# A change to a kernel

A Trainium2 kernel in raw Bass. Each change is traced through the code before it is run; then its result is given, and at the end why.

## The inputs

From the reference program:

~~~python
D_MODEL = 1024
BATCH = 1
SEQ = 256
DEPTH = 2
MEM_LEN = 256
EPS = 1e-6
SB_HEADS = 8
SB_HEAD_DIM = 64
SB_WIDTH = SB_HEADS * SB_HEAD_DIM
SB_BLOCK = 128
GLA_HEADS = 4
GLA_DK = 64
GLA_DV = 128
GLA_KW = GLA_HEADS * GLA_DK
GLA_VW = GLA_HEADS * GLA_DV
GLA_GATE_RANK = 16
GLA_GATE_TAU = 16.0
GLA_CHUNK = 64
CA_HEADS = 4
CA_HEAD_DIM = 128
CA_WIDTH = CA_HEADS * CA_HEAD_DIM
N_BRANCH = 3
IN_SPLITS = (SB_WIDTH, SB_WIDTH, SB_WIDTH, GLA_KW, GLA_KW, GLA_VW, GLA_GATE_RANK, GLA_VW, CA_WIDTH, N_BRANCH * D_MODEL)
IN_WIDTH = 3 * SB_WIDTH + 2 * GLA_KW + 2 * GLA_VW + GLA_GATE_RANK + CA_WIDTH + N_BRANCH * D_MODEL
D_FF = 2816
N_EXPERTS = 8
TOP_K = 2
D_FF_EXPERT = 3584
N_DENSE = (DEPTH + 1) // 2
N_MOE = DEPTH // 2
kernel_name = 'hybrid_sb_gla_memxattn_moe_trunk'
_drawn_inputs = setup_inputs
def setup_inputs(seed: int = 0) -> dict:
    key = jax.random.key(seed)
    ks = jax.random.split(key, 24)
    f32 = jnp.float32
    L = DEPTH
    def nrm(k, shape, fan_in):
        return jax.random.normal(k, shape, f32) * (fan_in ** -0.5)
    def gain(k, shape):
        return 1.0 + 0.1 * jax.random.normal(k, shape, f32)
    return {
        'x': jax.random.normal(ks[0], (BATCH, SEQ, D_MODEL), f32),
        'mem': jax.random.normal(ks[1], (BATCH, MEM_LEN, D_MODEL), f32),
        'mix_norm_g': gain(ks[2], (L, D_MODEL)),
        'w_in': nrm(ks[3], (L, D_MODEL, IN_WIDTH), D_MODEL),
        'sb_q_g': gain(ks[4], (L, SB_HEAD_DIM)),
        'sb_k_g': gain(ks[5], (L, SB_HEAD_DIM)),
        'gla_a_up': nrm(ks[6], (L, GLA_GATE_RANK, GLA_KW), GLA_GATE_RANK),
        'gla_a_b': 0.1 * jax.random.normal(ks[7], (L, GLA_KW), f32),
        'gla_o_g': gain(ks[8], (L, GLA_DV)),
        'ca_q_g': gain(ks[9], (L, CA_HEAD_DIM)),
        'ca_k_g': gain(ks[10], (L, CA_HEAD_DIM)),
        'mem_norm_g': gain(ks[11], (L, D_MODEL)),
        'w_mem_kv': nrm(ks[12], (L, D_MODEL, 2 * CA_WIDTH), D_MODEL),
        'w_br_sb': nrm(ks[13], (L, SB_WIDTH, D_MODEL), SB_WIDTH),
        'w_br_gla': nrm(ks[14], (L, GLA_VW, D_MODEL), GLA_VW),
        'w_br_ca': nrm(ks[15], (L, CA_WIDTH, D_MODEL), CA_WIDTH),
        'w_out': nrm(ks[16], (L, D_MODEL, D_MODEL), D_MODEL),
        'ffn_norm_g': gain(ks[17], (L, D_MODEL)),
        'ff_w_gate_up': nrm(ks[18], (N_DENSE, D_MODEL, 2 * D_FF), D_MODEL),
        'ff_w_down': nrm(ks[19], (N_DENSE, D_FF, D_MODEL), D_FF),
        'moe_w_router': nrm(ks[20], (N_MOE, D_MODEL, N_EXPERTS), D_MODEL),
        'moe_w_gate_up': nrm(ks[21], (N_MOE, N_EXPERTS, D_MODEL, 2 * D_FF_EXPERT), D_MODEL),
        'moe_w_down': nrm(ks[22], (N_MOE, N_EXPERTS, D_FF_EXPERT, D_MODEL), D_FF_EXPERT),
    }
def setup_inputs(seed=0):
    import zlib
    import numpy as np
    out = dict(_drawn_inputs(seed))
    spreads = {}
    factors = {'ca_q_g': 2.844}
    for name, (base, spread) in spreads.items():
        noise = np.random.default_rng([zlib.crc32(name.encode()), seed]).standard_normal(out[name].shape)
        drawn = base * np.exp(spread * noise) if base else spread * noise
        out[name] = __import__('jax').numpy.asarray(drawn.astype(out[name].dtype))
    for name, factor in factors.items():
        out[name] = (out[name] * factor).astype(out[name].dtype)
    return out
~~~

## The kernel

This version passes the check below. Parts that the changes do not touch are left out, as marked.

~~~python
from contextlib import ExitStack
import concourse.bass as bass
from concourse import mybir
F32 = mybir.dt.float32
F32R = mybir.dt.float32r
I32 = mybir.dt.int32
U32 = mybir.dt.uint32
ALU = mybir.AluOpType
ACT = mybir.ActivationFunctionType
AX = mybir.AxisListType
P = 128
SEQ, DM, MEM = 256, 1024, 256
NT = SEQ // P
# ... lines 14 to 16 left out
BW = 512
SB_HEADS, SB_DH = 8, 64
GLA_HEADS, GLA_DK, GLA_DV, GLA_CHUNK, GATE_RANK, GATE_TAU = 4, 64, 128, 64, 16, 16.0
CA_HEADS, CA_DH = 4, 128
# ... lines 21 to 33 left out
EXP_RAW, LOAD = 21, 3
# ... lines 35 to 38 left out
FF_BLOCKS = [(c, min(BW, D_FF - c)) for c in range(0, D_FF, BW)]
FF_PARTS = [FF_BLOCKS[:3], FF_BLOCKS[3:]]
FF_KT = 3 * BW // P
STEP = [(c, min(DM, D_EXP - c)) for c in range(0, D_EXP, DM)]
STEPS = len(STEP)
GU = [KT * 2 * w // EXP_SLAB for _, w in STEP]
DN = [w // P * DM // EXP_SLAB for _, w in STEP]
EXP_SLABS = sum(GU) + sum(DN)
SINGLE_SLOTS = 2
SINGLE = SINGLE_SLOTS * EXP_SLABS
# ... lines 49 to 54 stand in the diff
TURN = (EXP_RAW - SINGLE) % FIRST_RAW
def blocks_of(i):
    return BLOCKS_AT[i] if type(i) is int and i < len(BLOCKS_AT) else FEW_BLOCKS
def column(n):
    return slice(n, n + 1) if type(n) is int else bass.ds(n, 1)
def is_first(i):
    return type(i) is int and i == 0
WIDE_BLOCKS, FEW_BLOCKS = 3, 2
CAP, FEW = WIDE_BLOCKS * LANE, FEW_BLOCKS * LANE
BLOCKS_AT = (3, 2, 3, 2, 3, 3, 2)
FEW_SLOTS = EXPERTS - BLOCKS_AT.count(WIDE_BLOCKS)
RANK_OF_SLOT = (0, 1, 5, 2, 6, 7, 3, 4)
OVER = 6
# ... lines 68 to 86 left out
def product_table(w_in, w_mem_kv, w_br, w_out, ff_gu, ff_down):
    table = []
    def add(name, layer, kind, lhs, slabs, width, banks, taker):
        p = Product(name, layer, kind, lhs, slabs, width, banks, taker)
        p.first = sum(len(q.slabs) for q in table)
        p.end = p.first + len(slabs)
        p.before = [q for q in table if q.banks & banks][-3:]
# ... lines 94 to 98 left out
    def cols(name, layer, w, c, width, lhs, taker, pair=None):
# ... lines 100 to 108 left out
        add(name, layer, "cols", lhs, slabs, width, pairs[pair], taker)
    def rows(name, layer, w, r, n, lhs, banks):
        slabs = [w[r + P * k:r + P * (k + 1), :] for k in range(n)]
        add(name, layer, "rows", lhs, slabs, DM, banks, "rows")
    for l in range(LAYERS):
        cols("mem_k", l, w_mem_kv[l], 0, BW, "xt0", "act")
        for name, c in (("sb_q", C_SBQ), ("sb_k", C_SBK), ("sb_v", C_SBV)):
            cols(name, l, w_in[l], c, BW, "xt1", "act")
        cols("mem_v", l, w_mem_kv[l], BW, BW, "xt0", "act")
# ... lines 118 to 125 left out
        if l == 0:
            for part in FF_PARTS:
                for c, width in part:
                    cols("ff_gate", l, ff_gu, c, width, "xt0", "act", 0)
                    cols("ff_up", l, ff_gu, D_FF + c, width, "xt0", "dve", 1)
                rows("ff_down", l, ff_down, part[0][0], sum(x[1] for x in part) // P, "ht", four)
    [p for p in table if p.name == "ff_gate"][0].set_groups([GROUP], {0})
    return table
def trunk(nc, x_in, mem_in, mix_norm_g, w_in, sb_q_g, sb_k_g, gla_a_up, gla_a_b, gla_o_g, ca_q_g,
# ... lines 135 to 143 left out
    with ExitStack() as ctx:
        def sb(name, shape, dt=F32):
            return ctx.enter_context(nc.sbuf_tensor(name, shape, dt))
        def sem(name):
            return ctx.enter_context(nc.semaphore(name))
        xs = sb("xs", [P, NT, DM])
        head_gains = sb("head_gains", [P, LAYERS, 5])
        ms = sb("ms", [P, 8])
        rstd = sb("rstd", [P, 8])
        hms, hrs = sb("hms", [P, 16]), sb("hrs", [P, 16])
        half = sb("half", [P, 16])
        nms, nrstd = sb("nms", [P, NT]), sb("nrstd", [P, NT])
        mem_rstd = sb("mem_rstd", [P, NT])
        ident = sb("ident", [P, P])
        neg_tri = sb("neg_tri", [P, P])
        neg_one = sb("neg_one", [P, P])
        rev_tri = sb("rev_tri", [P, P])
        slot_i = sb("slot_i", [1, 1 + EXPERTS + OVER], I32)
        topu = sb("topu", [P, NT, EXPERTS], U32)
        route_w = sb("route_w", [P, KT, EXPERTS])
        route_g = sb("route_g", [P, KT])
        hn = sb("hn", [P, NT, DM])
        with ExitStack() as trunk_only:
            def early(name, shape, dt=F32):
                return trunk_only.enter_context(nc.sbuf_tensor(name, shape, dt))
            qT = early("qT", [P, 4, SEQ])
            kT = early("kT", [P, 4, SEQ])
# ... lines 171 to 176 left out
            cqT = early("cqT", [P, CA_HEADS, SEQ])
# ... lines 178 to 186 left out
            xt0 = early("xt0", [P, 2, KT, SEQ], F32R)
            tri = early("tri", [P, 2, P], F32R)
            a_up = early("a_up", [BIAS + 1, LAYERS, GLA_HEADS * GLA_DK])
            gaT = early("gaT", [BIAS + 1, SEQ])
            cum_tri = early("cum_tri", [P, P])
        exp_raw = sb("exp_raw", [P, EXP_RAW, EXP_SLAB])
        yf = sb("yf", [P, 2, WIDE_BLOCKS * OUT], F32R)
        hs = sb("hs", [P, WIDE_BLOCKS * STEP[0][1] // LANES])
# ... lines 195 to 201 stand in the diff
        route_s = hf[:, 1, 512:768].rearrange("p (t c) -> p t c", t=NT)
        route_pick = small[:, 0:EXPERTS]
        exp_slots = [exp_raw[:, n, :] for n in range(EXP_RAW)] + [exp_extra[:, :]]
        route_x = exp_raw[:, 19, :].rearrange("p (t k c) -> p t k c", t=NT, k=KT)
# ... lines 206 to 208 left out
        ht = r1[:, 0:2 * FF_KT * SEQ].rearrange("p (s k t) -> p s k t", s=2, k=FF_KT)
# ... lines 210 to 222 left out
        ecT, einvT = view(1024, 2, SEQ), view(1536, 2, SEQ)
        erev, kend = view(2048, NT, 256), view(2560, NT, 256)
        qdT, kiT = view(3072, 2, SEQ), view(3584, 2, SEQ)
# ... lines 226 to 229 left out
        pT = view(2048, NT, CA_HEADS, SEQ)
        utri, ones = neg_tri, neg_one
        iota_c = rev_tri
        def sm(a, *dims):
# ... lines 234 to 236 left out
            v = small[:, a:a + n]
# ... lines 238 to 240 left out
        picks = small[:, 32:64].rearrange("p (c t e) -> p c t e", c=2, t=NT)
# ... lines 242 to 246 left out
        count, key, rank, cap, few = (sm(240 + 8 * i, E) for i in range(5))
        base = sm(288, OVER)
        pos, comb = sm(296, NT, E), sm(312, NT, E)
        ahead_of = sm(328, E, E)
# ... lines 251 to 257 stand in the diff
        raw_ready = [sem(f"raw_ready{i}") for i in range(RAW)]
        hi_ready, lo_ready, slab_used = sem("hi_ready"), sem("lo_ready"), sem("slab_used")
        taken = {"act": sem("act_took"), "dve": sem("dve_took"), "rows": sem("tile_took")}
        tile_done, left_done = sem("tile_done"), sem("left_done")
        side_ready, side_free = sem("side_ready"), sem("side_free")
# ... lines 263 to 307 left out
        def place(i, j):
            n = i * EXP_SLABS + j if type(i) is int else SINGLE
            return PLACES[(n + TURN) % FIRST_RAW if n < SINGLE else j % EXP_RAW]
# ... lines 311 to 321 left out
        def token_column(i, b):
            if is_first(i):
                return (b + 1) * BW
            return DM + (BW if type(i) is int and i == 1 else 0) + b * OUT
        def banks_before(i):
            known = min(i, len(BLOCKS_AT)) if type(i) is int else len(BLOCKS_AT)
# ... lines 328 to 341 stand in the diff
            return w_raw[:, j % RAW, :]
        def by_rows(a):
            return a.rearrange("p (k c) -> p k c", k=KT)
        def stacked(s):
# ... lines 346 to 351 left out
        def in_order(side_work, product, alone):
# ... lines 353 to 364 left out
            for p in table:
# ... lines 366 to 371 left out
                elif p.name in ("branch0", "branch1", "branch2"):
                    finish({"branch0": "sb", "branch1": "gla", "branch2": "ca"}[p.name])
# ... lines 374 to 384 left out
        def side_names(p):
            return {"mem_k": ["head"], "sb_q": ["head"], "sb_k": ["head"], "ca_q": ["head"],
                    "sb_v": ["sb"], "gla_r": ["gla", "ca"], "ff_up": ["ff"]}.get(p.name, [])
        NORMED = ("mem_k", "sb_q", "sb_k", "ca_q")
        def split_slabs(p, splits_until, side, take, edge):
            for g, group in enumerate(p.groups):
                s = p.first + group[0] + 1 + AHEAD
                splits_until(s)
                if g not in p.by_tile:
                    side()
                    continue
                if g == 0:
                    edge("first")
# ... lines 398 to 443 left out
        def hidden_tile(p):
            c = [q for q in table if q.name == "ff_up"].index(p)
            part = [x for x in FF_PARTS if FF_BLOCKS[c] in x][0]
            return (FF_BLOCKS[c][0] - part[0][0]) // P
        @block.sync
        def _(sp):
# ... lines 450 to 504 left out
            def expert_slabs(e, i):
                end = EXP_SLABS if type(i) is int else END
                for j in range(0, end, LOAD):
                    sp.wait_ge(slab_used, i * EXP_SLABS + (PRE + j + LOAD - EXP_RAW))
                    n, at = j % EXP_RAW, place(i, j)
# ... lines 510 to 518 left out
            first = first_slabs()
            for s, src in enumerate(flat):
                if s == 2:
                    sp.dma_start(xs[:, :, :], tokens).then_inc(x_loaded, 16)
# ... lines 523 to 550 left out
            for t in range(NT):
                sp.wait_ge(added, slots * NT + (t + 1))
                sp.dma_start(result[:, t, :], xs[:, t, :]).then_inc(stored, 16)
            sp.wait_ge(stored, NT * 16)
        @block.gpsimd
        def _(pool):
            steps = 0
            def link(ins):
                nonlocal steps
                steps += 1
                ins.then_inc(pool_step, 1)
                pool.wait_ge(pool_step, steps)
# ... lines 563 to 652 left out
            def sb_work(l):
                for c in range(SB_HEADS // 2):
                    k = 4 * l + c
                    pool.wait_ge(sb_uu, k + 1)
                    link(pool.affine_select(out=sb_u[:, :, 0:P], in_=sb_u[:, :, 0:P],
                                            compare_op=ALU.is_gt, fill=0.0, base=0,
                                            pattern=[[0, 2], [1, P]], channel_multiplier=-1))
                    pool.affine_select(out=sb_u[:, :, SEQ:SEQ + P], in_=sb_u[:, :, SEQ:SEQ + P],
                                       compare_op=ALU.is_gt, fill=0.0, base=0,
                                       pattern=[[0, 2], [1, P]], channel_multiplier=-1)\
# ... lines 663 to 668 left out
                    link(pool.affine_select(out=sb_w[:, :, 0:P], in_=sb_w[:, :, 0:P],
                                            compare_op=ALU.is_gt, fill=0.0, base=0,
                                            pattern=[[0, 2], [1, P]], channel_multiplier=-1))
                    pool.affine_select(out=sb_w[:, :, SEQ:SEQ + P], in_=sb_w[:, :, SEQ:SEQ + P],
                                       compare_op=ALU.is_gt, fill=0.0, base=0,
                                       pattern=[[0, 2], [1, P]], channel_multiplier=-1)\
# ... lines 675 to 679 left out
            def gla_work(l):
# ... lines 681 to 689 left out
                pool.affine_select(out=scT, in_=scT, compare_op=ALU.is_ge, fill=0.0, base=0,
                                   pattern=[[0, 8], [1, P]], channel_multiplier=-1)\
# ... lines 692 to 706 left out
            def side_work(p):
                l = p.layer
                for name in side_names(p):
                    yield name, (head_work() if name == "head" else sb_work(l) if name == "sb"
# ... lines 711 to 717 left out
            link(pool.tensor_tensor(route_pick, ident[:, 0:E], ident[:, LANE:LANE + E], ALU.add))
            for g in range(2, LANES):
                link(pool.tensor_tensor(route_pick, route_pick, ident[:, g * LANE:g * LANE + E],
                                        ALU.add))
            pool.tensor_tensor(route_pad[:, :, 0:E], route_w[:, :, :],
                               route_g[:, :].unsqueeze(2).broadcast_to([P, KT, E]), ALU.mult)\
                .then_inc(route_folded, 1)
            link(pool.memset(ones[:, :], 1.0))
            link(pool.memset(utri[:, :], 1.0))
            link(pool.affine_select(out=utri[:, :], in_=utri[:, :], compare_op=ALU.is_gt, fill=0.0,
                                    base=0, pattern=[[1, P]], channel_multiplier=-1))
# ... lines 729 to 735 stand in the diff
            link(pool.iota(order, pattern=[[1, OVER]], base=1, channel_multiplier=0,
                           allow_small_or_imprecise_dtypes=True))
            pool.iota(iota_e, pattern=[[1, E]], base=0, channel_multiplier=0,
                      allow_small_or_imprecise_dtypes=True).then_inc(r_const, 1)
            inverse_root()
        @block.scalar
        def _(act):
            steps = 0
            def link(ins):
                nonlocal steps
                steps += 1
                ins.then_inc(act_step, 1)
                act.wait_ge(act_step, steps)
# ... lines 749 to 769 left out
            def square(src, t, last=False):
                if last and t == 0:
                    act.wait_ge(turn_lo, turns)
                elif last:
                    act.wait_ge(route_act, 1)
                    act.wait_ge(route_dve, 1)
                dump = ps[:, (1 - t) * DM:(2 - t) * DM] if last else gates[:, t, :]
# ... lines 777 to 838 left out
            def bank(p, t):
# ... lines 840 to 843 left out
            def product(p, side, finish):
# ... lines 845 to 867 left out
                if p.name == "gla_a":
                    at = min(p.banks) * BW
# ... lines 870 to 901 left out
            def sb_work(l):
                for c in range(SB_HEADS // 2):
# ... lines 904 to 926 left out
                    act.activation(ot[0][:, 0, c, :], ps[:, 0:SEQ], ACT.Copy).then_inc(sb_hi, 1)
# ... lines 928 to 1032 left out
            def expert(i, blocks, blocks_ago, blocks_next):
# ... lines 1034 to 1036 left out
                for s in range(STEPS):
                    used += GU[s]
                    act.wait_ge(slab_used, used)
                    if s > 0 or not is_first(i):
                        act.wait_ge(e_turned, i * STEPS + s)
# ... lines 1042 to 1055 left out
        def _(dve):
            steps = 0
            def link(ins):
                nonlocal steps
                steps += 1
                ins.then_inc(dve_step, 1)
                dve.wait_ge(dve_step, steps)
# ... lines 1063 to 1082 left out
            def mean_square(t):
                dve.wait_ge(norm_sq, norms + t + 1)
                dve.tensor_scalar(nms[:, t:t + 1], nms[:, t:t + 1], 1.0 / DM, EPS, ALU.mult,
                                  ALU.add).then_inc(norm_ms, 1)
# ... lines 1087 to 1179 left out
            def take(p, t):
# ... lines 1181 to 1187 left out
                if last_out(p) and t == NT - 1:
                    dve.wait_ge(left_done, 1)
                    dve.tensor_tensor(xs[:, t, LEFT], pa[:, t * DM:t * DM + BW],
                                      xs[:, t, LEFT], ALU.add).then_inc(route_sum, 1)
# ... lines 1192 to 1196 left out
                    dve.tensor_tensor(xs[:, t, RIGHT], pa[:, t * DM + BW:(t + 1) * DM],
                                      xs[:, t, RIGHT], ALU.add).then_inc(route_sum, 1)
# ... lines 1199 to 1202 left out
                if p.name == "out" and t == NT - 1:
# ... lines 1204 to 1206 left out
                    dve.tensor_tensor(xs[:, t, RIGHT], pa[:, t * DM + BW:(t + 1) * DM],
                                      xs[:, t, RIGHT], ALU.add).then_inc(taken["rows"], 1)
# ... lines 1209 to 1253 left out
            def mean_squares(n, dh, ms):
# ... lines 1255 to 1261 left out
                dve.tensor_scalar(ms[:, 0:NT * n], ms[:, 0:NT * n], 1.0 / dh, EPS, ALU.mult,
                                  ALU.add).then_inc(head_ms, 1)
# ... lines 1264 to 1291 left out
            def sb_work(l):
                for c in range(SB_HEADS // 2):
# ... lines 1294 to 1297 left out
                    dve.scalar_tensor_tensor(out=sb_u, in0=z, scalar=0.0, in1=sb_e, op0=ALU.max,
                                             op1=ALU.add).then_inc(sb_uu, 1)
# ... lines 1300 to 1320 left out
            def gla_work(l):
# ... lines 1322 to 1336 left out
                for t in range(NT):
                    v = ps[:, t * BW:(t + 1) * BW].rearrange("p (a b t) -> p a b t", a=2, b=2)
                    cols = slice(t * P, (t + 1) * P)
# ... lines 1340 to 1347 left out
                for c in range(3):
# ... lines 1349 to 1353 left out
                    last = (c + 1) * GLA_CHUNK - 1
# ... lines 1355 to 1375 left out
                dve.tensor_tensor(go, go, gr[:, :, :], ALU.mult).then_inc(gla_scaled, 1)
# ... lines 1377 to 1380 left out
                for t in range(NT):
                    cols = slice(t * P, (t + 1) * P)
# ... lines 1383 to 1391 left out
            def ca_work(l):
# ... lines 1393 to 1405 left out
                dve.tensor_tensor(probs, probs, rstd[:, 0:n].unsqueeze(2).broadcast_to([P, n, MEM]),
                                  ALU.mult).then_inc(ca_scaled, 1)
# ... lines 1408 to 1427 left out
            def ff_work(width, k0):
# ... lines 1429 to 1432 left out
                for t in range(NT):
                    cols = slice(t * P, (t + 1) * P)
# ... lines 1435 to 1466 left out
            dve.tensor_tensor(assign, pick1, pick2, ALU.add).then_inc(r_assign, 1)
# ... lines 1468 to 1478 left out
            def turn_tokens(i, blocks):
                for n, part in enumerate(token_banks(i, blocks)):
                    at, w = token_column(i, part[0]), len(part) * OUT
# ... lines 1482 to 1487 left out
            dve.tensor_tensor(wd, wd, nrstd[:, :], ALU.mult).then_inc(r_gap, 1)
            def slot_tables():
# ... lines 1490 to 1492 left out
                link(dve.scalar_tensor_tensor(out=key, in0=count, scalar=float(E), in1=iota_e,
                                              op0=ALU.mult, op1=ALU.add))
# ... lines 1495 to 1498 left out
                link(dve.tensor_reduce(rank, ahead_of, AX.X, ALU.add))
                link(dve.tensor_scalar(few, rank, 1.0, None, ALU.is_ge))
                link(dve.scalar_tensor_tensor(out=few, in0=rank, scalar=float(FEW_SLOTS), in1=few,
                                              op0=ALU.is_le, op1=ALU.mult))
                link(dve.tensor_scalar(cap, few, float(FEW - CAP), float(CAP), ALU.mult, ALU.add))
                link(dve.tensor_tensor(excess, count, cap, ALU.subtract))
                link(dve.tensor_scalar(over, excess, 0.0, None, ALU.is_gt))
                for n in range(1, -(-(SEQ - FEW) // FEW)):
                    link(dve.scalar_tensor_tensor(out=over, in0=excess, scalar=float(n * FEW),
                                                  in1=over, op0=ALU.is_gt, op1=ALU.add))
                link(dve.tensor_tensor_scan(oidx, over, ozero, 0.0, ALU.add, ALU.add))
                link(dve.tensor_scalar(slotf[:, 0:1], oidx[:, E - 1:E], float(E), None, ALU.add))
# ... lines 1511 to 1519 left out
                link(dve.tensor_tensor(spare, spare, mtmp[:, 0:OVER, :], ALU.mult))
                link(dve.tensor_tensor(mtmp, mk, iota_e.unsqueeze(1).broadcast_to(every_slot),
                                       ALU.mult))
                link(dve.tensor_reduce(slotf[:, 1:1 + SLOTS], mtmp, AX.X, ALU.add))
                dve.tensor_copy(slot_i[0:1, :], slotf[0:1, :]).then_inc(r_table, 1)
                dve.wait_ge(r_wd, 1)
                link(dve.tensor_scalar(w1, wd, 1.0, None, ALU.add))
                link(dve.reciprocal(w1, w1))
                link(dve.tensor_tensor(w2, w1, wd, ALU.mult))
                link(dve.tensor_tensor(pick1, pick1, w1.unsqueeze(2).broadcast_to([P, NT, E]),
                                       ALU.mult))
                link(dve.tensor_tensor(pick2, pick2, w2.unsqueeze(2).broadcast_to([P, NT, E]),
                                       ALU.mult))
                link(dve.tensor_tensor(comb, pick1, pick2, ALU.add))
                link(dve.tensor_scalar(start_at, before, 1.0, float(-FEW), ALU.add, ALU.mult))
                link(dve.tensor_tensor(start_at, start_at, cap, ALU.add))
                link(dve.tensor_tensor(mtmp[:, 0:OVER, :], spare,
                                       start_at.unsqueeze(1).broadcast_to(three), ALU.mult))
                link(dve.tensor_reduce(base, mtmp[:, 0:OVER, :], AX.X, ALU.add))
                link(dve.scalar_tensor_tensor(out=base, in0=order, scalar=float(FEW), in1=base,
                                              op0=ALU.mult, op1=ALU.add))
                for t in range(NT):
                    link(dve.tensor_tensor(mtmp, mk, pos[:, t:t + 1, :].broadcast_to(every_slot),
                                           ALU.mult))
                    link(dve.tensor_reduce(slot_pos[:, t, 0:SLOTS], mtmp, AX.X, ALU.add))
                    link(dve.tensor_tensor(slot_pos[:, t, E:SLOTS], slot_pos[:, t, E:SLOTS], base,
                                           ALU.subtract))
                    link(dve.tensor_tensor(mtmp, mk, comb[:, t:t + 1, :].broadcast_to(every_slot),
                                           ALU.mult))
                    link(dve.tensor_reduce(slot_comb[:, t, 1:1 + SLOTS], mtmp, AX.X, ALU.add))
                name_positions(0)
                dve.wait_ge(pos_ready, 1)
                name_tokens(1)
            def name_tokens(i):
                for t in range(NT):
                    dve.tensor_scalar(sel[:, t, :], iota_c[:, 0:CAP], slot_pos[:, t, column(i)],
                                      None, ALU.is_equal).then_inc(sel_ready, 1)
# ... lines 1557 to 1574 stand in the diff
                name_positions(i + 1)
                if not is_first(i):
                    name_tokens(i + 1)
            def output_lo(n, blocks):
                dve.wait_ge(y_hi, n)
                dve.tensor_tensor(yf[:, 1, 0:blocks * OUT], ps[:, 0:blocks * OUT],
                                  yf[:, 0, 0:blocks * OUT].bitcast(F32), ALU.subtract)\
                    .then_inc(y_ready, 1)
            def expert(i, blocks, blocks_ago, blocks_next):
# ... lines 1584 to 1586 left out
                for s in range(STEPS):
# ... lines 1588 to 1591 left out
                    dve.wait_ge(e_silu, i * STEPS + (s + 1))
                    dve.tensor_tensor(hidden_rows(s, blocks), gate_up(s, 1, blocks),
                                      hidden_rows(s, blocks), ALU.mult).then_inc(e_h, 1)
                    dve.wait_ge(e_h, i * STEPS + (s + 1))
                    n = blocks * lanes_wide(s)
                    dve.transpose(hf[:, s % 2, 0:n], hs[:, 0:n]).then_inc(e_turned, 1)
# ... lines 1598 to 1604 left out
            dve.wait_ge(r_table, 1)
            slots = dve.value_load(slot_i[0:1, 0:1], min_val=EXPERTS, max_val=SLOTS)
            for i in range(1, len(BLOCKS_AT)):
                expert(i, blocks_of(i), blocks_of(i - 1), blocks_of(i + 1))
            with dve.Fori(len(BLOCKS_AT), slots) as i:
# ... lines 1610 to 1620 stand in the diff
            frees = 0
            def enter():
                nonlocal frees
                if frees:
# ... lines 1625 to 1628 left out
            def turn_tokens(normed, banks, t, first=False):
# ... lines 1630 to 1635 left out
                src = start_x[t] if first else hn[:, t, :]
# ... lines 1637 to 1641 left out
            def idle_turns(n, bank):
                for _ in range(n):
                    pe.matmul(pa[:, bank * BW:bank * BW + P], ident[:, :], ident[:, :], start=True,
# ... lines 1645 to 1709 left out
            def product(p, side, finish):
# ... lines 1711 to 1730 left out
                def multiply(n, tiles):
# ... lines 1732 to 1743 left out
                    for kk in range(per):
                        k = n * per + kk
                        for t in tiles:
                            hi, lo = (lhs[:, h, k, t * P:(t + 1) * P] for h in range(2))
                            for c in range(0, p.width, BW):
                                w = min(BW, p.width - c)
                                at = kk * p.width + c
# ... lines 1751 to 1757 left out
                def multiply_halves(group, t):
                    for c in range(2):
                        for i, n in enumerate(group):
                            s = p.first + n
                            hi, lo = (lhs[:, h, n, t * P:(t + 1) * P] for h in range(2))
                            at = slice(c * BW, (c + 1) * BW)
# ... lines 1764 to 1774 left out
                for g, group in enumerate(p.groups):
# ... lines 1776 to 1781 left out
                    for t in range(NT):
# ... lines 1783 to 1789 left out
                        for i, n in enumerate(group):
                            ins = multiply(n, [t])
                            last = n == group[-1]
# ... lines 1793 to 1824 left out
            def mm(dst, a, b, start, stop):
                return pe.matmul(dst, a, b, start=start, stop=stop, skip_group_check=True)
# ... lines 1827 to 1865 left out
            def gla_work(l):
# ... lines 1867 to 1895 left out
                for b in range(2):
                    for t in range(NT):
                        for h in range(2):
                            r = slice(h * GLA_DK, (h + 1) * GLA_DK)
                            cols = slice(t * P, (t + 1) * P)
                            at = (2 + h) * BW + (b * NT + t) * P
                            mm(ps[:, at:at + P], kiT[r, b, cols], qdT[r, b, cols],
                               b == 0 and t == 0, True)
                for c in range(3):
                    t, r = c // 2, slice((c % 2) * GLA_CHUNK, (c % 2 + 1) * GLA_CHUNK)
                    for b in range(2):
                        for h in range(2):
                            head = 2 * b + h
                            at = (c % 2) * BW + (c // 2) * 256 + b * GLA_DV
# ... lines 1910 to 1919 left out
                for b in range(2):
                    for t in range(NT):
                        for h in range(2):
                            head, at = 2 * b + h, h * BW + (b * NT + t) * P
                            mm(ps[:, at:at + P], scT[:, h * 4 + b * NT + t, :],
                               gv[:, t, head * GLA_DV:(head + 1) * GLA_DV], b == 0 and t == 0, False)
                for b in range(2):
                    for c in range(1, 4):
                        for h in range(2):
                            r = slice(h * GLA_DK, (h + 1) * GLA_DK)
                            o = slice((c % 2) * GLA_CHUNK, (c % 2 + 1) * GLA_CHUNK)
                            at = h * BW + (b * NT + c // 2) * P
# ... lines 1932 to 1946 left out
            def ca_work(l):
# ... lines 1948 to 1950 left out
                for t in range(NT):
                    for h in range(CA_HEADS):
                        at = (t * CA_HEADS + h) * MEM
# ... lines 1954 to 1963 left out
                for m in range(NT):
                    for t in range(NT):
                        for h in range(CA_HEADS):
                            at = m * 2 * BW + h * SEQ + t * P
# ... lines 1968 to 1976 left out
                for h in range(CA_HEADS):
                    for m in range(NT):
                        ins = mm(ps[:, h * SEQ:(h + 1) * SEQ], cv[:, m, h * CA_DH:(h + 1) * CA_DH],
# ... lines 1980 to 1993 left out
            def side_work(p):
                l = p.layer
                for name in side_names(p):
                    yield name, (head_work() if name == "head" else sb_work(l) if name == "sb"
# ... lines 1998 to 2017 left out
            mm(pa[:, BW:BW + NT * E], utri[:, :], assign.rearrange("p t e -> p (t e)"), True, False)
            mm(pa[:, BW + E:BW + 2 * E], ones[:, :], assign[:, 0, :], False, True)\
                .then_inc(route_pos, 1)
            mm(pa[:, 3 * BW:3 * BW + E], ones[:, :], assign[:, 0, :], True, False)
            mm(pa[:, 3 * BW:3 * BW + E], ones[:, :], assign[:, 1, :], False, True)\
                .then_inc(route_count, 1)
            idle_passes(1, 2)
            def gather(n, blocks):
                ends = [part[-1] for part in token_banks(n, blocks)]
                for b in range(blocks):
                    at = token_column(n, b)
                    for t in range(NT):
                        if b == 0:
                            pe.wait_ge(sel_ready, n * NT + (t + 1))
                        for g in range(LANES):
                            ins = mm(lane(ps, g)[:, at:at + OUT],
                                     sel[:, t, b * LANE:(b + 1) * LANE],
                                     hn[:, t, g * OUT:(g + 1) * OUT],
                                     at % BW == 0 and t == 0, t == NT - 1)
                    if b in ends:
                        ins.then_inc(gathered, 1)
            gather(0, blocks_of(0))
            def scatter_slot(n, blocks):
# ... lines 2041 to 2063 stand in the diff
                    pe.wait_ge(added, i * NT + NT)
                pe.wait_ge(pos_ready, i + 1)
                for t in range(NT):
                    ins = mm(ps[:, DM + t * P:DM + (t + 1) * P],
                             pos_now[:, t:t + 1].broadcast_to([P, P]), ident[:, :], t == 0, True)
                ins.then_inc(selt_turned, 1)
            def expert(i, blocks, blocks_ago, blocks_next):
                j = 0
                def gate_and_up(s, part):
                    nonlocal j
                    w = 2 * lanes_wide(s)
                    n = KT // GU[s]
                    banks = token_banks(i, blocks)
                    for q in part:
                        wait_slab(pe, i, j)
                        for kk in range(n):
                            k = q * n + kk
                            for b in range(blocks):
                                for m, bank in enumerate(banks):
                                    if s == 0 and k == 0 and b == bank[0]:
                                        pe.wait_ge(x_ready, banks_before(i) + (m + 1))
                                for g in range(LANES):
                                    c = kk * LANES * w + g * w
                                    ins = mm(lane(pa, g)[:, b * BW:b * BW + w],
                                             xf[:, (b * KT + k) * LANE:(b * KT + k + 1) * LANE],
                                             exp_slots[place(i, j)][:, c:c + w],
                                             k == 0, k == KT - 1)
                        ins.then_inc(slab_used, 1)
                        j += 1
# ... lines 2093 to 2113 stand in the diff
                if is_first(i):
                    turn_choice(i)
                    gather(1, blocks_next)
                else:
                    scatter_slot(i, blocks_ago)
                pe.wait_ge(e_h, i * STEPS + 1)
# ... lines 2120 to 2124 left out
                for s in range(2, STEPS):
                    if s == STEPS - 1 and not is_first(i):
                        pe.wait_ge(selt_ready, i + 1)
                        gather(i + 1, blocks_next)
                    pe.wait_ge(e_h, i * STEPS + s)
                    gate_and_up(s, range(GU[s]))
                    if s < STEPS - 1:
                        down(s - 1, range(DN[s - 1]))
                down(STEPS - 2, range(DN[STEPS - 2]))
                down(STEPS - 1, range(DN[STEPS - 1]))
# ... lines 2135 to 2139 left out
            with pe.Fori(len(BLOCKS_AT), slots) as i:
                expert(i, FEW_BLOCKS, FEW_BLOCKS, FEW_BLOCKS)
# ... lines 2142 to 2144 left out
            for t, bank in enumerate((ps, pa)):
                scatter_last(t, bank).then_inc(tail_scattered, 1)
# ... lines 2147 to 2149 left out
def expert_slabs_in_order(gate_up, down):
# ... lines 2151 to 2159 left out
    def gate_and_up(s):
        c, w = STEP[s]
        both = gate_up.reshape(EXPERTS, LANES, KT, LANE, 2, D_EXP)[:, :, :, :, :, c:c + w]
        both = both.transpose(0, 2, 1, 3, 4, 5)
        both = both.reshape(EXPERTS, KT, P, 2, LANES, w // LANES).transpose(0, 1, 2, 4, 3, 5)
        put(both.reshape(EXPERTS, KT, P, 2 * w))
    def rows_of_down(s):
        c, w = STEP[s]
        rows = down[:, c:c + w].reshape(EXPERTS, LANES, w // P, LANE, DM)
        put(rows.transpose(0, 2, 1, 3, 4).reshape(EXPERTS, w // P, P, DM))
    for s in range(STEPS):
# ... lines 2171 to 2173 left out
    rows_of_down(STEPS - 1)
# ... lines 2175 to 2195 left out
~~~

## The check

Each version is built for the chip and then run in the instruction-level simulator with its race detector on. The run must end, and the outputs must be finite and agree with the reference within bounds. A version can fail by a data race, a semaphore race, a deadlock, NaN or inf, wrong values, a read of memory that it has not written, or a refusal by the build. The simulator fills memory that was never written with NaN and refuses most reads of bytes that still belong to an earlier tile. The race detector takes semaphore waits and drains, with what follows from them, as order. Queue order serves between TensorE's matmuls and transposes, except in the row-tile case below; on another engine it does not order a compute instruction's write after an earlier compute instruction's read, whatever the distance. It also counts as data races, when nothing orders them, two engines on one PSUM bank and 32-partition quadrant, reads included; two matmuls from different row tiles of one tiling mode into one bank and quadrant; and two Pool instructions in which different Q7 cores both read or both write the same 16 partitions, the cores being counted from each operand's start partition. A wait on an engine's compute instruction covers its earlier compute instructions. Most reads of SBUF or PSUM bytes last written under another tensor's name are refused, padding included.

## Change 1, to the kernel above

~~~diff
--- before.py
+++ after.py
@@ -49,6 +49,7 @@
 END = EXP_SLABS - 2 * LOAD
 HT = DM // P
 LANE, LANES = 32, 4
+PAIR, HALVES = 2 * LANE, 2
 OUT = DM // LANES
 HT_END = STEP[-1][1] // P
 assert EXP_SLABS % EXP_RAW == 0 and EXP_RAW % LOAD == 0
@@ -195,7 +196,7 @@
         xf = sb("xf", [P, WIDE_BLOCKS * OUT])
         hf = sb("hf", [P, 2, WIDE_BLOCKS * STEP[0][1] // LANES])
         sel = sb("sel", [P, NT, CAP])
-        selT = sb("selT", [P, WIDE_BLOCKS, SEQ], F32R)
+        selT = sb("selT", [P, 2, SEQ], F32R)
         small = sb("small", [P, 768])
         exp_extra = sb("exp_extra", [P, EXP_SLAB])
         route_pad = hf[:, 1, 256:512].rearrange("p (k c) -> p k c", c=LANE)
@@ -251,7 +252,7 @@
         slot_pos, slot_comb = sm(400, NT, SLOTS + 1), sm(432, NT, SLOTS + 1)
         before, excess, start_at = sm(464, E), sm(472, E), sm(480, E)
         mk, mtmp = sm(496, SLOTS, E), sm(608, SLOTS, E)
-        pos_now, row_no = small[:, 744:744 + NT], small[:, 748:748 + WIDE_BLOCKS]
+        pos_now, row_no = small[:, 744:744 + NT], small[:, 748:750]
         iota_e, rank_of_slot, order = sm(720, E), sm(728, E), sm(736, OVER)
         pa = ctx.enter_context(nc.psum_tensor("pa", [P, 4 * BW], F32))
         ps = ctx.enter_context(nc.psum_tensor("ps", [P, 4 * BW], F32))
@@ -328,14 +329,15 @@
             return sum(len(token_banks(n, b)) for n, b in enumerate(BLOCKS_AT[:known])) + (i - known)
         def lanes_wide(s):
             return STEP[s][1] // LANES
-        def hidden_chunks(s):
-            return lanes_wide(s) // LANE
         def gate_up(s, h, blocks):
             w = lanes_wide(s)
-            return pa[:, 0:blocks * BW].rearrange("p (b c) -> p b c", c=BW)[:, :, h * w:(h + 1) * w]
+            return pa[:, 0:blocks * BW].rearrange("p (b c) -> p b c", c=BW)[:, :, h * w:(h + 1) * w]\
+                .rearrange("p b (k c) -> p b k c", c=LANE)
         def hidden_rows(s, blocks):
             w = lanes_wide(s)
-            return hs[:, 0:blocks * w].rearrange("p (b c) -> p b c", c=w)
+            return hs[:, 0:blocks * w].rearrange("p (k b c) -> p b k c", b=blocks, c=LANE)
+        def half_rows(a, h):
+            return a[h * PAIR:(h + 1) * PAIR]
         def lane(a, g):
             return a[g * LANE:(g + 1) * LANE]
         def raw_slot(j):
@@ -729,7 +731,8 @@
             link(pool.iota(iota_c[:, :], pattern=[[1, P]], base=1, channel_multiplier=0,
                            allow_small_or_imprecise_dtypes=True))
             for g in range(LANES):
-                link(pool.iota(lane(row_no, g), pattern=[[LANE, WIDE_BLOCKS]], base=1,
+                link(pool.iota(lane(row_no, g), pattern=[[PAIR - g % 2 * LANE, 2]],
+                               base=1 + g % 2 * LANE,
                                channel_multiplier=1, allow_small_or_imprecise_dtypes=True))
             for n, r in enumerate(RANK_OF_SLOT):
                 link(pool.memset(rank_of_slot[:, n:n + 1], float(r)))
@@ -1557,18 +1560,16 @@
             def name_positions(i):
                 dve.tensor_copy(pos_now.unsqueeze(2), slot_pos[:, :, column(i)])\
                     .then_inc(pos_ready, 1)
-            by_lane = ps[:, :].rearrange("p (g t c) -> p g t c", g=LANES, t=NT)
-            xs_lane = xs[:, :, :].rearrange("p t (g c) -> p t g c", g=LANES)
             def add_slot(i):
                 dve.wait_ge(scattered, i)
                 for t in range(NT):
-                    dve.scalar_tensor_tensor(out=xs_lane[:, t], in0=by_lane[:, :, t, :],
+                    dve.scalar_tensor_tensor(out=xs[:, t, :], in0=ps[:, t * DM:(t + 1) * DM],
                                              scalar=slot_comb[:, t, column(i)],
-                                             in1=xs_lane[:, t], op0=ALU.mult, op1=ALU.add)\
+                                             in1=xs[:, t, :], op0=ALU.mult, op1=ALU.add)\
                         .then_inc(added, 1)
             def choose(i, blocks):
                 dve.wait_ge(selt_turned, i + 1)
-                for b in range(blocks):
+                for b in range(blocks - 1):
                     ins = dve.tensor_scalar(selT[:, b, :], ps[:, DM:DM + SEQ], row_no[:, b:b + 1],
                                             None, ALU.is_equal)
                 ins.then_inc(selt_ready, 1)
@@ -1610,11 +1611,9 @@
                 expert(i, FEW_BLOCKS, FEW_BLOCKS, FEW_BLOCKS)
             for t, bank in enumerate((ps, pa)):
                 dve.wait_ge(tail_scattered, t + 1)
-                dve.scalar_tensor_tensor(out=xs_lane[:, t],
-                                         in0=bank[:, :].rearrange("p (g c) -> p g c", g=LANES)
-                                         [:, :, 0:OUT],
+                dve.scalar_tensor_tensor(out=xs[:, t, :], in0=bank[:, 0:DM],
                                          scalar=slot_comb[:, t, column(slots)],
-                                         in1=xs_lane[:, t], op0=ALU.mult, op1=ALU.add)\
+                                         in1=xs[:, t, :], op0=ALU.mult, op1=ALU.add)\
                     .then_inc(added, 1)
         @block.tensor
         def _(pe):
@@ -2041,23 +2040,26 @@
                 pe.wait_ge(selt_ready, n)
                 pe.wait_ge(y_ready, n)
                 for t in range(NT):
-                    for b in range(blocks):
-                        for part in range(2):
-                            for g in range(LANES):
-                                c = g * BW + t * OUT
-                                ins = mm(ps[:, c:c + OUT],
-                                         lane(selT, g)[:, b, t * P:(t + 1) * P],
-                                         lane(yf, g)[:, part, b * OUT:(b + 1) * OUT],
-                                         b == 0 and part == 0 and t == 0,
-                                         b == blocks - 1 and part == 1)
+                    cols = slice(t * P, (t + 1) * P)
+                    for part in range(2):
+                        for h in range(HALVES):
+                            ins = mm(ps[:, t * DM + h * BW:t * DM + (h + 1) * BW],
+                                     half_rows(selT, h)[:, 0, cols],
+                                     half_rows(yf, h)[:, part, 0:BW], part == 0,
+                                     part == 1 and blocks == 2)
+                    if blocks == 2:
+                        continue
+                    for part in range(2):
+                        for g in range(LANES):
+                            c = t * DM + g * OUT
+                            ins = mm(ps[:, c:c + OUT], lane(selT, g)[:, 1, cols],
+                                     lane(yf, g)[:, part, BW:BW + OUT], False, part == 1)
                 ins.then_inc(scattered, 1)
             def scatter_last(t, bank):
-                for b in range(FEW_BLOCKS):
-                    for g in range(LANES):
-                        ins = mm(bank[:, g * BW:g * BW + OUT],
-                                 lane(selT, g)[:, b, t * P:(t + 1) * P].bitcast(F32),
-                                 lane(hs, g)[:, b * OUT:(b + 1) * OUT], b == 0,
-                                 b == FEW_BLOCKS - 1)
+                for h in range(HALVES):
+                    ins = mm(bank[:, h * BW:(h + 1) * BW],
+                             half_rows(selT, h)[:, 0, t * P:(t + 1) * P].bitcast(F32),
+                             half_rows(hs, h)[:, 0:BW], True, True)
                 return ins
             def turn_choice(i):
                 if not is_first(i):
@@ -2093,21 +2095,24 @@
                 def down(s, part):
                     nonlocal j
                     pe.wait_ge(e_turned, i * STEPS + (s + 1))
-                    chunks = hidden_chunks(s)
                     n = EXP_SLAB // DM
                     for q in part:
                         wait_slab(pe, i, j)
                         for kk in range(n):
                             k = q * n + kk
-                            for b in range(blocks):
-                                for g in range(LANES):
-                                    c = kk * DM + g * OUT
-                                    ins = mm(lane(ps, g)[:, b * OUT:(b + 1) * OUT],
-                                             hf[:, s % 2, (b * chunks + k) * LANE:
-                                                (b * chunks + k + 1) * LANE],
-                                             exp_slots[place(i, j)][:, c:c + OUT],
-                                             s == 0 and k == 0 and b * OUT % BW == 0,
-                                             s == STEPS - 1 and k == HT_END - 1)
+                            first, last = s == 0 and k == 0, s == STEPS - 1 and k == HT_END - 1
+                            at = k * blocks * LANE
+                            hidden = hf[:, s % 2, at:at + blocks * LANE]
+                            for h in range(HALVES):
+                                c = kk * DM + h * BW
+                                ins = mm(half_rows(ps, h)[:, 0:BW], hidden[:, 0:PAIR],
+                                         exp_slots[place(i, j)][:, c:c + BW], first, last)
+                            if blocks == 2:
+                                continue
+                            for g in range(LANES):
+                                c = kk * DM + g * OUT
+                                ins = mm(lane(ps, g)[:, BW:BW + OUT], hidden[:, PAIR:],
+                                         exp_slots[place(i, j)][:, c:c + OUT], first, last)
                         ins.then_inc(slab_used, 1)
                         j += 1
                 gate_and_up(0, range(GU[0]))
~~~

### Trace

1. Hunks in order.
- Constants: `PAIR` = 64, `HALVES` = 2.
- `selT` shrinks to [P, 2, SEQ], and `row_no` to `small[:, 748:750]`.
- `hidden_chunks` is removed. `gate_up` becomes a 4-D view (p b k c) of `pa`, and `hidden_rows` views `hs` in (k b c) order. `half_rows` is new.
- The Pool `iota` into `row_no` gets a new pattern and base.
- `add_slot` reads `ps[:, t*DM:(t+1)*DM]`. `choose` writes `blocks - 1` columns of `selT`. The tail add reads `bank[:, 0:DM]`.
- `scatter_slot`: 64-row matmuls fill whole banks of `ps`, then 32-row matmuls handle block 2.
- `scatter_last`: two 64-row matmuls into banks 0 and 1.
- `down`: 64-partition outputs into `ps` bank 0, then 32-partition outputs at columns 512 to 767.

2. Shapes. BW = 512, OUT = 256, DM = 1024. `STEP` widths are 1024, 1024, 1024, 512, so `lanes_wide` is 256 or 128, which gives 8 or 4 chunks of 32. Both `gate_up` and `hidden_rows` have shape [128, blocks, k, 32], three free dims. The ScalarE silu that uses these views is left out. SBUF use only shrinks.

3. Does `down` read the right hidden columns? `hs` column (k*blocks + b)*32 + c holds block b, chunk k. `dve.transpose(hf[:, s % 2, 0:n], hs[:, 0:n])` transposes 32×32 blocks in place by column position. For blocks = 3 and k = 2, `at` = 192, so `hidden` is columns 192 to 287: block 0, block 1, block 2. `hidden[:, 0:PAIR]` yields 64 output partitions, tokens 0 to 63. For the last trip, s = 3 and k = 3 give 288 to 383, inside n = 384. The indexing agrees.

4. Layout and written-bits in `down`. Half h writes partitions 64h to 64h+63, columns 0 to 511, holding model columns 512h onward. With `first`, h = 0 clears bank 0 on quadrants 0 and 1, and h = 1 clears quadrants 2 and 3. Block 2 goes to bank 1, lane g on quadrant g, each with its own `first`. No group clears another's bits. The contraction spans all 128 partitions, so these are column tiles of one row tile. The bytes written are `ps[:, 0:blocks*OUT]`, exactly what `output_lo` reads.

5. `row_no`. Step `PAIR - g % 2 * LANE`, base `1 + g % 2 * LANE`, with r the row in the lane:
- g = 0, 2: column 0 is 1 + r, column 1 is 65 + r.
- g = 1, 3: column 0 is 33 + r, column 1 is 33 + 32 + r = 65 + r.

Column 0 therefore numbers 1 to 64 in each half, and column 1 numbers 65 to 96 in each lane. That matches step 4. Each `iota` is still wrapped in `link`.

6. `choose`. blocks = 2 writes `selT[:, 0]` only, and blocks = 3 writes both columns. `scatter_slot(i, blocks_ago)` reads column 1 only when blocks = 3. The call of `choose` is left out. The increment stays on the last instruction of the loop, which runs at least once.

7. `scatter_slot`, 64-row part. For t = 0, h = 0 reads partitions 0 to 63 and writes columns 0 to 511, bank 0. h = 1 reads partitions 64 to 127 and writes bank 1. For t = 1 the banks are 2 and 3. Each 64-row tile has its own bank within a t, and banks differ between the two t. `part == 0` clears and fills the whole bank on all 128 partitions, and part 1 accumulates. For blocks = 2 this section closes cleanly.

8. `scatter_slot`, block 2 part. `BLOCKS_AT[0]` = 3, so the first call, `scatter_slot(1, blocks_ago)` with `blocks_of(0)` = 3, enters this loop. With `c = t * DM + g * OUT` and t = 0:
- g = 0: columns 0 to 255, bank 0, operands from partitions 0 to 31.
- g = 1: columns 256 to 511, bank 0, operands from partitions 32 to 63.
- g = 2: columns 512 to 767, bank 1, operands from partitions 64 to 95.
- g = 3: columns 768 to 1023, bank 1, operands from partitions 96 to 127.

Each output spans 128 partitions, since `cols` is 128 wide, so all four quadrants are written. The values add up, because the bits are set by step 7 and `start` is False.

9. Are g = 0 and g = 1 kept apart? They are different row tiles of the same 32-row tiling mode, writing one bank and the same quadrants, issued back to back. The removed line `c = g * BW + t * OUT` gave each lane its own bank, and that separation is gone. Between the two `mm` calls there is no wait and no drain. The only waits in the function are `selt_ready` and `y_ready` at the top, and the only increment is `scattered` at the end. The check does not accept queue order across row tiles of one tiling mode in one bank and quadrant. The Trainium skill, "PSUM — Partial Sum Buffer", states that different row tiles may not access one bank at the same time, that software must synchronise them, and that two such writes into one bank and quadrant raise a collision even though disjoint columns are involved in its other measured pairings. `skip_group_check=True` is named for accumulation groups and adds no ordering. This is a bank conflict, repeated for g = 2, 3 and for t = 1 in banks 2 and 3.

10. `add_slot` and its neighbours. It waits on `scattered`, then reads banks 0 and 1 for t = 0 and banks 2 and 3 for t = 1. It has one PSUM input and writes the same `xs` bytes as before. `turn_choice` waits for `added` to reach `i * NT + NT`, which covers both reads before bank 2 is rewritten. The semaphore counts are unchanged.

11. `scatter_last`. h = 0 writes bank 0 and h = 1 bank 1 of `ps` for t = 0, and the same of `pa` for t = 1. Each row half has its own bank, and each matmul has 512 columns with start and stop. The tail add reads `bank[:, 0:DM]`, all written. The writer of `hs[:, 0:BW]` is left out, and the range read equals the old 2 × OUT.

12. Weighing. The new operands are within printed limits: at most 512 output columns and start partitions 0, 32, 64 or 96. Layout, numbering and written-bits close in steps 3 to 7, 10 and 11. The fault of step 9 does not depend on data or schedule, and it is met at the first scatter, during expert slot 1. The forecast is a data race, reported between the g = 0 and g = 1 matmuls into `ps` bank 0.

Verdict before the run: it fails with a data race (chance of passing: 7 in 100).

### Result

The version failed with a data race.

~~~text
PsumBankConflict: PSUM bank conflict (core 0): PE WRITE(ps) and the earlier PE WRITE(ps) both use PSUM bank 4, partitions 0-31, and nothing orders them: the earlier instruction is PE instruction #4061 and engine PE is only synchronized with PE instructions through #3992. PSUM collision: two Tensor Engine matmuls from different row tiles (stationary operands at SBUF partitions 0 and 32, tiling mode 32x128) write the same PSUM bank quadrant (partitions 0-127 and 0-127) without ordering. The PE array runs different row tiles of one tiling mode concurrently; on trn2 this is NRT error 1004 (PSUM_COLLISION) at 4 or more fp32 columns per matmul and silently wrong sums at 1-2 columns.
Prior Instruction I-9525 :  PE Matmult out=[dt.float32@ps_set:[[2048, 128], [1, 256]]] in=[dt.float32r@yf_set+512:[[1536, 32], [1, 256]], dt.float32r@selT_set+256:[[512, 32], [1, 128]]] start_tensor_calc=False stop_tensor_calc=False tile_size=(32, 128) tile_position=(0, 0) 
Current Instruction I-9526 :  PE Matmult out=[dt.float32@ps_set+256:[[2048, 128], [1, 256]]] in=[dt.float32r@yf_set+49664:[[1536, 32], [1, 256]], dt.float32r@selT_set+16640:[[512, 32], [1, 128]]] start_tensor_calc=False stop_tensor_calc=False tile_size=(32, 128) tile_position=(32, 0) 
~~~

## Trying a fix

Step 9 found this. I-9525 is g = 0 at row 0 and I-9526 is g = 1 at row 32; bank 4 is bank 0 of `ps`, after the four banks of `pa`. A semaphore wait must order even lanes before odd ones.

~~~diff
--- before.py
+++ after.py
@@ -261,4 +261,5 @@
         taken = {"act": sem("act_took"), "dve": sem("dve_took"), "rows": sem("tile_took")}
         tile_done, left_done = sem("tile_done"), sem("left_done")
+        even_lanes = sem("even_lanes")
         side_ready, side_free = sem("side_ready"), sem("side_free")
         first_tile = [sem("mem_tile0_loaded"), sem("mem_tile1_loaded")]
@@ -2037,5 +2038,7 @@
                         ins.then_inc(gathered, 1)
             gather(0, blocks_of(0))
+            wide_scatters = 0
             def scatter_slot(n, blocks):
+                nonlocal wide_scatters
                 pe.wait_ge(selt_ready, n)
                 pe.wait_ge(y_ready, n)
@@ -2048,11 +2051,17 @@
                                      half_rows(yf, h)[:, part, 0:BW], part == 0,
                                      part == 1 and blocks == 2)
-                    if blocks == 2:
-                        continue
-                    for part in range(2):
-                        for g in range(LANES):
-                            c = t * DM + g * OUT
-                            ins = mm(ps[:, c:c + OUT], lane(selT, g)[:, 1, cols],
-                                     lane(yf, g)[:, part, BW:BW + OUT], False, part == 1)
+                if blocks > 2:
+                    wide_scatters += 1
+                    for odd in range(2):
+                        if odd:
+                            ins.then_inc(even_lanes, 1)
+                            pe.wait_ge(even_lanes, wide_scatters)
+                        for t in range(NT):
+                            cols = slice(t * P, (t + 1) * P)
+                            for part in range(2):
+                                for g in range(odd, LANES, 2):
+                                    c = t * DM + g * OUT
+                                    ins = mm(ps[:, c:c + OUT], lane(selT, g)[:, 1, cols],
+                                             lane(yf, g)[:, part, BW:BW + OUT], False, part == 1)
                 ins.then_inc(scattered, 1)
             def scatter_last(t, bank):
~~~

Within each pass the two lanes of one t use different banks, and the wait counts the last even matmul, which covers the earlier ones. Wide scatters occur only for unrolled slots, so the Python count matches the semaphore and the runtime loop never touches it. `scattered` still rises once, on the last matmul. The risks are one more semaphore, the meeting of 64-row and 32-row tiles in one bank, and a second fault in left-out lines behind the first. Chance of passing: 83 in 100.

The patched version passed the check.

The run confirms that the wait orders the 32-row tiles and that 64-row and 32-row tiles may meet in these banks under the check; the patched version was not run on a chip. The patch cures the fault and keeps the new layout. "A semaphore wait must order even lanes before odd ones" is too strong: the reverse order, a drain in place of the wait, or a separate bank per lane would also do.

## Why change 1 failed

The deciding rule is in the message and in the Trainium skill, "PSUM — Partial Sum Buffer": different row tiles of one tiling mode may not write one PSUM bank and quadrant without synchronisation. The kernel before the change was protected by `c = g * BW + t * OUT`, which gave each lane its own bank. A chip would be harmed: the skill page reports error 1004 at 4 or more fp32 columns per matmul, and these matmuls write 256.

The trace in hindsight. Steps 8 and 9 decided it: `BLOCKS_AT[0]` = 3 sends the first scatter into the block 2 loop, and step 9 missed no order between its lanes. Step 2 rested on the left-out silu, step 6 on the left-out call of `choose`, and step 11 on the left-out writer of `hs[:, 0:BW]`. Step 9 read `skip_group_check=True` from its name alone, and the failing run bears out that it gave no ordering. The patched version keeps the layouts of `down`, `row_no`, `choose`, `add_slot` and `scatter_last` and the 64-row part of `scatter_slot`, so its pass covers those parts under the check as well. The message reports one pair at t = 0, so it does not itself show the repeats for g = 2, 3 and t = 1; the patch orders those too.

To carry over. When a change re-lays the PSUM output of matmuls whose operands start at different SBUF partitions, divide each fp32 output column offset, counted from a bank boundary, by 512 and check that no two row tiles of one tiling mode land in the same bank and quadrant without a wait or a drain between them.
